# A change to a kernel

A Trainium2 kernel in Tile for eight cores. Each change is traced through the code before it is run; then its result is given, and at the end why.

## The inputs

From the reference program:

~~~python
D_MODEL = 2048
BATCH = 1
SEQ = 256
DEPTH = 1
ATTN_WIDTH = D_MODEL // 2
CONV_WIDTH = D_MODEL - ATTN_WIDTH
HEAD_DIM = 128
N_HEADS = ATTN_WIDTH // HEAD_DIM
IN_COLS = 3 * ATTN_WIDTH + 2 * CONV_WIDTH
BLOCK = 256
TOP_BLOCKS = 3
Q_CHUNK = 16
CONV_K = 31
N_BUCKETS = 32
MAX_DISTANCE = 128
N_GROUPS = 4
EXPERTS_PER_GROUP = 8
N_EXPERTS = N_GROUPS * EXPERTS_PER_GROUP
EXPERT_TOP_K = 2
D_EXPERT = 256
PLE_DIM = 256
ALPHA = (2 * DEPTH) ** 0.25
BETA = (8 * DEPTH) ** -0.25
LN_EPS = 1e-5
kernel_name = "hymba_moba_conformer_hmoe_deepnorm"
_drawn_inputs = setup_float32
def setup_float32(seed: int = 0) -> dict:
    key = jax.random.key(0)
    ks = jax.random.split(key, 24)
    f32 = jnp.float32
    nrm = lambda k, shape, s: jax.random.normal(k, shape, f32) * s
    return {
        "x": nrm(ks[0], (BATCH, SEQ, D_MODEL), 1.0),
        "p": nrm(ks[1], (DEPTH, BATCH, SEQ, PLE_DIM), 1.0),
        "w_in": nrm(ks[2], (DEPTH, D_MODEL, IN_COLS), D_MODEL ** -0.5),
        "conv_w": nrm(ks[3], (DEPTH, CONV_K, CONV_WIDTH), CONV_K ** -0.5),
        "conv_b": nrm(ks[4], (DEPTH, CONV_WIDTH), 0.02),
        "conv_ln_g": 1.0 + nrm(ks[5], (DEPTH, CONV_WIDTH), 0.02),
        "conv_ln_b": nrm(ks[6], (DEPTH, CONV_WIDTH), 0.02),
        "w_out": nrm(ks[7], (DEPTH, ATTN_WIDTH + CONV_WIDTH, D_MODEL), BETA * D_MODEL ** -0.5),
        "rel_bias": nrm(ks[8], (N_BUCKETS, N_HEADS), 0.5),
        "ln1_g": 1.0 + nrm(ks[9], (DEPTH, D_MODEL), 0.02),
        "ln1_b": nrm(ks[10], (DEPTH, D_MODEL), 0.02),
        "router_g_w": nrm(ks[11], (DEPTH, D_MODEL, N_GROUPS), D_MODEL ** -0.5),
        "router_g_b": nrm(ks[12], (DEPTH, N_GROUPS), 0.01),
        "router_e_w": nrm(ks[13], (DEPTH, D_MODEL, N_EXPERTS), D_MODEL ** -0.5),
        "router_e_b": nrm(ks[14], (DEPTH, N_EXPERTS), 0.01),
        "expert_w_gu": nrm(ks[15], (DEPTH, N_EXPERTS, D_MODEL, 2 * D_EXPERT), D_MODEL ** -0.5),
        "expert_w_down": nrm(ks[16], (DEPTH, N_EXPERTS, D_EXPERT, D_MODEL), BETA * D_EXPERT ** -0.5),
        "ln2_g": 1.0 + nrm(ks[17], (DEPTH, D_MODEL), 0.02),
        "ln2_b": nrm(ks[18], (DEPTH, D_MODEL), 0.02),
        "ple_w": nrm(ks[19], (DEPTH, PLE_DIM, D_MODEL), 0.5 * PLE_DIM ** -0.5),
        "ple_gate_w": nrm(ks[20], (DEPTH, D_MODEL, D_MODEL), D_MODEL ** -0.5),
    }
def setup_float32(seed=0):
    import zlib
    import numpy as np
    out = dict(_drawn_inputs(seed))
    spreads = {}
    factors = {'conv_b': 3.532,
     'conv_ln_g': 6.003,
     'conv_ln_b': 5.896,
     'router_g_b': 6.491,
     'router_e_b': 5.383,
     'ln2_g': 2.909,
     'ln2_b': 2.928}
    for name, (base, spread) in spreads.items():
        noise = np.random.default_rng([zlib.crc32(name.encode()), seed]).standard_normal(out[name].shape)
        drawn = base * np.exp(spread * noise) if base else spread * noise
        out[name] = __import__('jax').numpy.asarray(drawn.astype(out[name].dtype))
    for name, factor in factors.items():
        out[name] = (out[name] * factor).astype(out[name].dtype)
    return out
def setup_inputs():
    return {k: jnp.asarray(v).astype(jnp.bfloat16) for k, v in setup_float32(0).items()}
~~~

## The kernel

This version passes the check below.

~~~python
import math
import numpy as np
from concourse import mybir
import concourse.bass as bass
BF = mybir.dt.bfloat16
F32 = mybir.dt.float32
I32 = mybir.dt.int32
ALU = mybir.AluOpType
ACT = mybir.ActivationFunctionType
AX = mybir.AxisListType.X
MESH = ("core_a", "core_b", "hbm")
GROUPS = [list(range(8))]
ALPHA = 2.0 ** 0.25
EPS = 1e-5
NEG = -1e30
CAP = 64
def input_shard_spec():
    return {
        "conv_w": (None, None, MESH),
        "conv_b": (None, MESH),
        "conv_ln_g": (None, MESH),
        "conv_ln_b": (None, MESH),
        "rel_bias": (None, MESH),
        "expert_w_gu": (None, MESH, None, None),
        "expert_w_down": (None, MESH, None, None),
        "ple_w": (None, None, MESH),
        "ple_gate_w": (None, None, MESH),
    }
def _bucket_onehot():
    n_b, max_d = 32, 128
    x = np.arange(384)
    r = 255 - x
    n = np.maximum(r, 0)
    half = n_b // 2
    nf = np.maximum(n, half).astype(np.float32)
    large = half + (np.log(nf / np.float32(half)) / np.float32(math.log(max_d / half)) * np.float32(n_b - half)).astype(np.int32)
    large = np.minimum(large, n_b - 1)
    b = np.where(n < half, n, large)
    oh = np.zeros((33, 384), np.float32)
    for i in range(384):
        if r[i] >= 0:
            oh[b[i], i] = 1.0
        else:
            oh[32, i] = 1.0
    return oh
def kernel(tc, ins, outs):
    nc = tc.nc
    V, S, T, G = nc.vector, nc.scalar, nc.tensor, nc.gpsimd
    onehot_dram = nc.inline_tensor(_bucket_onehot(), name="bucket_onehot")
    sync_dep = mybir.DependencyInfo(mybir.DependencyClass.Sync, mybir.DependencyReason.DATA)
    def send(cc, k, out, in_, **pattern):
        inc = cc.remote_dma_broadcast_einops(out, in_, remote_sem=cc.sems[k], **pattern)
        cc.wait_inc(cc.sems[k], inc, acquire=[out])
    with (
        tc.sbuf_pool(name="w", bufs=1) as wp,
        tc.sbuf_pool(name="c", bufs=1) as cp,
        tc.sbuf_pool(name="a", bufs=1) as ap,
        tc.sbuf_pool(name="t", bufs=4) as tp_,
        tc.sbuf_pool(name="b", bufs=5) as bp,
        tc.psum_pool(name="ps_mm", bufs=4) as pmm,
        tc.psum_pool(name="ps_sm", bufs=1) as psm,
        tc.psum_pool(name="ps_wm", bufs=1) as pwm,
        tc.psum_pool(name="ps_tp", bufs=2) as ptp,
    ):
        pid = nc.sync.partition_id()
        def rstd_of(mean, msq, n, nm):
            v = ap.tile([128, n], F32, name=nm + "_v")
            V.tensor_tensor(v[:], mean, mean, op=ALU.mult)
            V.tensor_tensor(v[:], msq, v[:], op=ALU.subtract)
            V.tensor_scalar(v[:], v[:], 0.0, EPS, op0=ALU.max, op1=ALU.add)
            r = ap.tile([128, n], F32, name=nm + "_r")
            G.tensor_tensor(r[:], v[:], nhalf[:, 0:n], op=ALU.pow)
            return r
        wsrc = cp.tile([128, 512], BF, name="wsrc")
        V.memset(wsrc[:], 0.0)
        wps_ = pwm.tile([128, 512], F32, name="wm")
        def keep_clock(n, after=None, w=512):
            if after is None:
                for _ in range(n):
                    T.matmul(wps_[:, 0:w], wsrc[:, 0:128], wsrc[:, 0:w], start=True, stop=True)
            else:
                with tc.issue_after(after.ins):
                    for _ in range(n):
                        T.matmul(wps_[:, 0:w], wsrc[:, 0:128], wsrc[:, 0:w], start=True, stop=True)
        diag = bp.tile([128, 31, 128], BF, name="diag", tag="big")
        x = bp.tile([128, 2, 2048], BF, name="x", tag="big")
        paced = []
        def stream(out, in_, depth=3):
            d = nc.sync.dma_start(out=out, in_=in_)
            if len(paced) >= depth:
                tc.add_manual_dep(d.ins, paced[-depth].ins.name, sync_dep, reason="pace the weight stream")
            paced.append(d)
            return d
        relb = cp.tile([33, 1], BF, name="relb")
        V.memset(relb[:], NEG)
        S.dma_start(out=relb[0:32, :], in_=ins["rel_bias"][:, :])
        oh_f = cp.tile([33, 384], F32, name="oh_f")
        S.dma_start(out=oh_f[:], in_=onehot_dram[:])
        cstk = cp.tile([34, 128], BF, name="cstk")
        S.dma_start(out=cstk[0:31, :], in_=ins["conv_w"][0])
        S.dma_start(out=cstk[31:32, :], in_=ins["conv_b"][:, :])
        S.dma_start(out=cstk[32:33, :], in_=ins["conv_ln_g"][:, :])
        S.dma_start(out=cstk[33:34, :], in_=ins["conv_ln_b"][:, :])
        for c in range(4):
            nc.sync.dma_start(
                out=x[:, :, c * 512:(c + 1) * 512],
                in_=ins["x"][0, :, c * 512:(c + 1) * 512].rearrange("(i p) f -> p i f", p=128),
            )
        wi = wp.tile([128, 5, 16, 128], BF, name="wi", tag="wi")
        for j in (4, 3, 0, 1, 2):
            src = ins["w_in"][0, :, bass.ds(pid * 128 + j * 1024, 128)].rearrange("(k p) c -> p k c", p=128)
            for kh in range(2):
                stream(wi[:, j, kh * 8:kh * 8 + 8], src[:, kh * 8:kh * 8 + 8])
        wo = wp.tile([128, 2, 2048], BF, name="wo", tag="wo")
        for r in (1, 0):
            stream(wo[:, r, :], ins["w_out"][0, bass.ds(pid * 128 + r * 1024, 128), :])
        xown = ap.tile([128, 2, 256], BF, name="xown")
        for i in range(2):
            nc.sync.dma_start(
                out=xown[:, i, :],
                in_=ins["x"][0, bass.ds(pid * 16 + i * 128, 16), :].rearrange("a (q n) -> q a n", q=8),
            )
        lnp = {}
        def load_ln(nm):
            t = cp.tile([128, 256], BF, name=nm + "_t")
            src = ins[nm][0]
            nc.sync.dma_start(out=t[:], in_=bass.AP(tensor=src.tensor, offset=src.offset, ap=[[256, 8], [0, 16], [1, 256]]))
            lnp[nm] = t
        load_ln("ln1_g")
        load_ln("ln1_b")
        wrg = cp.tile([128, 8, 8], BF, name="wrg")
        nc.sync.dma_start(out=wrg[:], in_=ins["router_g_w"][0].rearrange("(q f h) e -> f q (h e)", q=8, h=2))
        wre = cp.tile([128, 8, 64], BF, name="wre")
        nc.sync.dma_start(out=wre[:], in_=ins["router_e_w"][0].rearrange("(q f h) e -> f q (h e)", q=8, h=2))
        rb = cp.tile([32, 36], BF, name="rb")
        nc.sync.dma_start(out=rb[:, 0:4], in_=ins["router_g_b"][0].partition_broadcast(32))
        nc.sync.dma_start(out=rb[:, 4:36], in_=ins["router_e_b"][0].partition_broadcast(32))
        wgu = []
        def load_gu(j):
            g = wp.tile([128, 16, 512], BF, name=f"wgu{j}", tag="wi" if j == 3 else f"wgu{j}")
            src = ins["expert_w_gu"][0, j].rearrange("(k p) c -> p k c", p=128)
            for k in range(8):
                stream(g[:, k * 2:(k + 1) * 2, :], src[:, k * 2:(k + 1) * 2, :])
            wgu.append(g)
        for j in range(3):
            load_gu(j)
        idb = cp.tile([128, 128], BF, name="idb")
        G.memset(idb[:], 1.0)
        G.affine_select(out=idb[:], in_=idb[:], pattern=[[-1, 128]], compare_op=ALU.is_equal, fill=0.0, base=0, channel_multiplier=1)
        idf = cp.tile([128, 128], F32, name="idf")
        V.tensor_copy(idf[:], idb[:])
        flip = cp.tile([128, 128], BF, name="flip")
        G.memset(flip[:], 1.0)
        G.affine_select(out=flip[:], in_=flip[:], pattern=[[1, 128]], compare_op=ALU.is_equal, fill=0.0, base=-127, channel_multiplier=1)
        upper = cp.tile([128, 128], BF, name="upper")
        G.memset(upper[:], 1.0)
        G.affine_select(out=upper[:], in_=upper[:], pattern=[[1, 128]], compare_op=ALU.is_gt, fill=0.0, base=0, channel_multiplier=-1)
        ones_b = cp.tile([128, 128], BF, name="ones_b")
        G.memset(ones_b[:], 1.0)
        ft = cp.tile([16, 8, 16], BF, name="ft")
        G.memset(ft[:], 1.0)
        G.affine_select(out=ft[:], in_=ft[:], pattern=[[0, 8], [1, 16]], compare_op=ALU.is_equal, fill=0.0, base=0, channel_multiplier=-1)
        nhalf = cp.tile([128, 2], F32, name="nhalf")
        G.memset(nhalf[:], -0.5)
        ones_f = cp.tile([128, 1], F32, name="ones_f")
        G.memset(ones_f[:], 1.0)
        ones128 = cp.tile([128, 128], F32, name="ones128")
        G.memset(ones128[:], 1.0)
        mean8 = cp.tile([8, 128], F32, name="mean8")
        G.memset(mean8[:], 1.0 / 1024.0)
        iota_i = cp.tile([128, CAP], I32, name="iota_i")
        G.iota(iota_i[:], pattern=[[1, CAP]], base=0, channel_multiplier=0)
        iota_f = cp.tile([128, CAP], F32, name="iota_f")
        G.tensor_copy(iota_f[:], iota_i[:])
        oh_b = cp.tile([33, 384], BF, name="oh_b")
        G.tensor_copy(oh_b[:], oh_f[:])
        cps = ptp.tile([128, 128], BF, name="tp")
        T.transpose(cps[:, 0:34], cstk[:], idb[0:34, 0:34])
        cpar = cp.tile([128, 34], F32, name="cpar")
        V.tensor_copy(cpar[:], cps[:, 0:34])
        cparh = cp.tile([128, 34], F32, name="cparh")
        V.tensor_scalar(cparh[:], cpar[:], 0.5, None, op0=ALU.mult)
        for k in range(20):
            G.tensor_scalar(diag[:, k, :], idb[:], cparh[:, k:k + 1], None, op0=ALU.mult)
        bps = psm.tile([128, 512], F32, name="sm")
        T.matmul(bps[0:1, 0:384], relb[:], oh_b[:], start=True, stop=True)
        rv = cp.tile([1, 384], BF, name="rv")
        V.tensor_copy(rv[:], bps[0:1, 0:384])
        hank = cp.tile([128, 256], BF, name="hank")
        rva = rv[:]
        S.dma_start(out=hank[:], in_=bass.AP(tensor=rva.tensor, offset=rva.offset, ap=[list(rva.ap[0]), [1, 128], [1, 256]]))
        xT = bp.tile([128, 16, 256], BF, name="xT", tag="big")
        for c in range(4):
            tp = ptp.tile([128, 4, 256], BF, name="tp")
            for kk in range(4):
                for i in range(2):
                    k = c * 4 + kk
                    T.transpose(tp[:, kk, i * 128:(i + 1) * 128], x[:, i, k * 128:(k + 1) * 128], idb[:])
            (V.tensor_copy if c % 2 == 0 else S.copy)(xT[:, c * 4:(c + 1) * 4, :], tp[:])
        keep_clock(16)
        st_r = ap.tile([8, 512], F32, name="st_r")
        cw = ap.tile([128, 2, 4], F32, name="cw")
        mixr = bp.tile([128, 8, 512], BF, name="mixr", tag="big")
        H = bp.tile([128, 8, 2, 256], BF, name="H", tag="big")
        with tc.collective(replica_groups=GROUPS, shared_outs=[st_r[:], mixr[:], H[:], cw[:]], sems=4) as ca:
            for k in range(20, 31):
                V.tensor_scalar(diag[:, k, :], idb[:], cparh[:, k:k + 1], None, op0=ALU.mult)
            def projT(j):
                ps = pmm.tile([128, 512], F32, name="mm")
                for k in range(16):
                    T.matmul(ps[:, 0:256], wi[:, j, k, :], xT[:, k, :], start=k == 0, stop=k == 15)
                return ps
            gps = projT(4)
            th = tp_.tile([128, 256], F32, name="th", tag="t1k")
            S.activation(th[:], gps[:, 0:256], ACT.Tanh, scale=0.5)
            aps = projT(3)
            upad = ap.tile([128, 288], BF, name="upad")
            V.memset(upad[:, 0:30], 0.0)
            V.scalar_tensor_tensor(upad[:, 30:286], th[:], 1.0, aps[:, 0:256], op0=ALU.add, op1=ALU.mult)
            qps = projT(0)
            qT = ap.tile([128, 256], BF, name="qT")
            S.activation(qT[:], qps[:, 0:256], ACT.Copy, scale=128.0 ** -0.5)
            kps = projT(1)
            kT = ap.tile([128, 256], BF, name="kT")
            V.tensor_copy(kT[:], kps[:, 0:256])
            yps = pmm.tile([128, 512], F32, name="mm")
            for k in range(31):
                T.matmul(yps[:, 0:256], diag[:, k, :], upad[:, k:k + 256], start=k == 0, stop=k == 30)
            yq = tp_.tile([128, 2, 256], F32, name="yq", tag="t2k")
            S.activation(yq[:, 0, :], yps[:, 0:256], ACT.Identity, bias=cpar[:, 31:32])
            S.activation(yq[:, 1, :], yps[:, 0:256], ACT.Square, bias=cpar[:, 31:32])
            stp = psm.tile([128, 512], F32, name="sm")
            T.matmul(stp[0:1, :], ones_f[:], yq[:].rearrange("p a b -> p (a b)"), start=True, stop=True)
            st_s = tp_.tile([1, 512], F32, name="st_s", tag="t2k")
            V.tensor_copy(st_s[:], stp[0:1, :])
            send(ca, 0, st_r[:], st_s[:], repeat="R p f -> S (R p) f")
            vps = pmm.tile([128, 512], F32, name="mm")
            for i in range(2):
                for k in range(16):
                    last_mm = T.matmul(vps[:, i * 128:(i + 1) * 128], xT[:, k, i * 128:(i + 1) * 128], wi[:, 2, k, :], start=k == 0, stop=k == 15)
            vt = ap.tile([128, 2, 128], BF, name="vt")
            V.tensor_copy(vt[:].rearrange("p a b -> p (a b)"), vps[:, 0:256])
            probs = ap.tile([128, 2, 256], BF, name="probs")
            for i in range(2):
                w = 128 * (i + 1)
                sp = pmm.tile([128, 512], F32, name="mm")
                T.matmul(sp[:, 0:w], qT[:, i * 128:(i + 1) * 128], kT[:, 0:w], start=True, stop=False)
                T.matmul(sp[:, 0:w], flip[:], hank[:, 128 * (1 - i):128 * (1 - i) + w], start=False, stop=True)
                mx = ap.tile([128, 1], F32, name=f"mx{i}")
                V.tensor_reduce(mx[:], sp[:, 0:w], axis=AX, op=ALU.max, negate=True)
                pe = tp_.tile([128, 256], F32, name=f"pe{i}", tag="t1k")
                sm = ap.tile([128, 1], F32, name=f"smx{i}")
                S.activation(pe[:, 0:w], sp[:, 0:w], ACT.Exp, bias=mx[:], accum_out=sm[:])
                rs = ap.tile([128, 1], F32, name=f"rs{i}")
                V.reciprocal(rs[:], sm[:])
                V.tensor_scalar(probs[:, i, 0:w], pe[:, 0:w], rs[:], None, op0=ALU.mult)
            ptt = ptp.tile([128, 3, 128], BF, name="tp")
            for n, (i, jt) in enumerate(((0, 0), (1, 0), (1, 1))):
                T.transpose(ptt[:, n, :], probs[:, i, jt * 128:(jt + 1) * 128], idb[:])
            pTt = ap.tile([128, 3, 128], BF, name="pTt")
            V.tensor_copy(pTt[:], ptt[:])
            ops_ = pmm.tile([128, 512], F32, name="mm")
            T.matmul(ops_[:, 0:128], vt[:, 0, :], pTt[:, 0, :], start=True, stop=True)
            T.matmul(ops_[:, 128:256], vt[:, 0, :], pTt[:, 1, :], start=True, stop=False)
            T.matmul(ops_[:, 128:256], vt[:, 1, :], pTt[:, 2, :], start=False, stop=True)
            catT = ap.tile([128, 2, 256], BF, name="catT")
            V.tensor_copy(catT[:, 0, :], ops_[:, 0:256])
            stb = psm.tile([128, 512], F32, name="sm")
            for i in range(2):
                for c in range(2):
                    T.matmul(stb[:, i * 2 + c:i * 2 + c + 1], st_r[:, c * 256 + i * 128:c * 256 + (i + 1) * 128], mean8[:, 0:1], start=True, stop=True)
            cst = ap.tile([128, 2, 2], F32, name="cst")
            V.tensor_copy(cst[:].rearrange("p i c -> p (i c)"), stb[:, 0:4])
            crs = rstd_of(cst[:, :, 0], cst[:, :, 1], 2, "cv")
            dg = tp_.tile([128, 2, 2, 128], F32, name="dg", tag="t2k")
            bst = psm.tile([128, 512], F32, name="sm")
            for i in range(2):
                V.tensor_scalar(dg[:, 0, i, :], idf[:], cst[:, i, 0:1], None, op0=ALU.mult)
                V.tensor_scalar(dg[:, 1, i, :], idf[:], crs[:, i:i + 1], None, op0=ALU.mult)
            T.matmul(bst[:], ones128[:], dg[:].rearrange("p c i t -> p (c i t)"), start=True, stop=True)
            yc = tp_.tile([128, 256], F32, name="yc", tag="t1k")
            V.tensor_tensor(yc[:], yq[:, 0, :], bst[:, 0:256], op=ALU.subtract)
            V.tensor_tensor(yc[:], yc[:], bst[:, 256:512], op=ALU.mult)
            V.tensor_scalar(yc[:], yc[:], cparh[:, 32:33], cparh[:, 33:34], op0=ALU.mult, op1=ALU.add)
            yt = tp_.tile([128, 256], F32, name="yt", tag="t1k")
            S.activation(yt[:], yc[:], ACT.Tanh)
            V.scalar_tensor_tensor(catT[:, 1, :], yt[:], 1.0, yc[:], op0=ALU.add, op1=ALU.mult)
            mixs = bp.tile([128, 8, 2, 256], BF, name="mixs", tag="big")
            n_ev = 0
            for i in range(2):
                for nb in range(4):
                    ps = pmm.tile([128, 512], F32, name="mm")
                    for r in range(2):
                        mix_mm = T.matmul(ps[:], catT[:, r, i * 128:(i + 1) * 128], wo[:, r, nb * 512:(nb + 1) * 512], start=r == 0, stop=r == 1)
                    (V.tensor_copy if n_ev % 2 == 0 else S.copy)(mixs[:, nb * 2:nb * 2 + 2, i, :], ps[:].rearrange("p (q n) -> p q n", q=2))
                    n_ev += 1
            keep_clock(60, last_mm, 256)
            load_gu(3)
            wdn = wp.tile([128, 8, 2048], BF, name="wdn")
            srd = ins["expert_w_down"][0].rearrange("j (k p) c -> p (j k) c", p=128)
            for nb in range(4):
                for jp in range(4):
                    stream(wdn[:, jp * 2:jp * 2 + 2, nb * 512:(nb + 1) * 512], srd[:, jp * 2:jp * 2 + 2, nb * 512:(nb + 1) * 512])
            send(ca, 1, mixr[:], mixs[:].rearrange("p q i n -> p q (i n)"), rearrange="R (S a) q f -> S (q a) R f", sizes={"a": 16, "q": 8})
            bps_ = psm.tile([128, 512], F32, name="sm")
            T.matmul(bps_[:, 0:128], ft[:].rearrange("p q a -> p (q a)"), ft[:].rearrange("p q a -> p (q a)"), start=True, stop=True)
            blk = cp.tile([128, 128], F32, name="blk")
            V.tensor_scalar(blk[:], bps_[:, 0:128], 1.0 / 2048.0, None, op0=ALU.mult)
            def stats_of(recv, resid, nm, prev_mm):
                ps = pmm.tile([128, 512], F32, name="mm")
                for r in range(8):
                    mm = T.matmul(ps[:], idb[:], recv[:, r, :], start=r == 0, stop=r == 7)
                keep_clock(16, prev_mm)
                st = ap.tile([128, 4], F32, name=nm + "st")
                z = tp_.tile([128, 2, 256], F32, name=nm + "z", tag="t2k")
                sq = tp_.tile([128, 2, 256], F32, name=nm + "sq", tag="t2k")
                for i in range(2):
                    V.scalar_tensor_tensor(z[:, i, :], resid[:, i, :], ALPHA, ps[:, i * 256:(i + 1) * 256], op0=ALU.mult, op1=ALU.add, accum_out=st[:, i:i + 1])
                    S.activation(sq[:, i, :], z[:, i, :], ACT.Square, accum_out=st[:, 2 + i:3 + i])
                sps = psm.tile([128, 512], F32, name="sm")
                T.matmul(sps[:, 0:4], blk[:], st[:], start=True, stop=True)
                ms = ap.tile([128, 4], F32, name=nm + "ms")
                V.tensor_copy(ms[:], sps[:, 0:4])
                return z, ms, mm
            h = ap.tile([128, 2, 256], F32, name="h")
            hb = ap.tile([128, 2, 256], BF, name="hb")
            z1, ms1, l1_mm = stats_of(mixr, xown, "l1", mix_mm)
            r1 = rstd_of(ms1[:, 0:2], ms1[:, 2:4], 2, "l1")
            for i in range(2):
                V.tensor_scalar(z1[:, i, :], z1[:, i, :], ms1[:, i:i + 1], r1[:, i:i + 1], op0=ALU.subtract, op1=ALU.mult)
                (V if i == 0 else G).tensor_tensor(z1[:, i, :], z1[:, i, :], lnp["ln1_g"][:], op=ALU.mult)
                (V if i == 0 else G).tensor_tensor(hb[:, i, :], z1[:, i, :], lnp["ln1_b"][:], op=ALU.add)
            hlo = ap.tile([128, 2, 256], BF, name="hlo")
            for i in range(2):
                V.tensor_tensor(h[:, i, :], z1[:, i, :], lnp["ln1_b"][:], op=ALU.add)
                V.tensor_tensor(hlo[:, i, :], h[:, i, :], hb[:, i, :], op=ALU.subtract)
            send(ca, 2, H[:].rearrange("p q i n -> p q (i n)"), hb[:].rearrange("p i n -> p (i n)"), repeat="R (q a) f -> S (R a) q f", sizes={"a": 16, "q": 8})
            wrb = cp.tile([128, 16, 36], BF, name="wrb")
            G.tensor_copy(wrb[:, :, 0:4], wrg[:].rearrange("p q (h e) -> p (q h) e", h=2))
            G.tensor_copy(wrb[:, :, 4:36], wre[:].rearrange("p q (h e) -> p (q h) e", h=2))
            hTs = []
            for src, nm in ((hb, "hi"), (hlo, "lo")):
                hps = ptp.tile([128, 512], BF, name="tp")
                for i in range(2):
                    for hf in range(2):
                        c = hf * 2 + i
                        T.transpose(hps[:, c * 128:(c + 1) * 128], src[:, i, hf::2], idb[:])
                hT = ap.tile([128, 2, 8, 2, 16], BF, name="hT" + nm)
                for hf in range(2):
                    (S.copy if hf == 0 else V.tensor_copy)(hT[:, hf].rearrange("p q i a -> p i q a"), hps[:, hf * 256:(hf + 1) * 256].rearrange("p (i q a) -> p i q a", i=2, q=8))
                hTs.append(hT)
            lps = psm.tile([128, 512], F32, name="sm")
            n_mm = 0
            for hT in hTs:
                for q in range(8):
                    for hf in range(2):
                        r_mm = T.matmul(lps[0:32, 0:36], hT[:, hf, q].rearrange("p i a -> p (i a)"), wrb[:, q * 2 + hf, :], start=n_mm == 0, stop=n_mm == 31)
                        n_mm += 1
            keep_clock(60, l1_mm, 128)
            lg = ap.tile([32, 36], F32, name="lg")
            V.tensor_tensor(lg[:], lps[0:32, 0:36], rb[:], op=ALU.add)
            gm = ap.tile([32, 1], F32, name="gm")
            V.tensor_reduce(gm[:], lg[:, 0:4], axis=AX, op=ALU.max)
            ngm = ap.tile([32, 1], F32, name="ngm")
            V.tensor_scalar(ngm[:], gm[:], -1.0, None, op0=ALU.mult)
            eg = ap.tile([32, 4], F32, name="eg")
            sg = ap.tile([32, 1], F32, name="sg")
            S.activation(eg[:], lg[:, 0:4], ACT.Exp, bias=ngm[:], accum_out=sg[:])
            gneg = ap.tile([32, 4], F32, name="gneg")
            V.tensor_scalar(gneg[:], lg[:, 0:4], gm[:], NEG, op0=ALU.is_lt, op1=ALU.mult)
            le = ap.tile([32, 4, 8], F32, name="le")
            V.tensor_tensor(le[:], lg[:, 4:36].rearrange("p (g e) -> p g e", g=4), gneg[:].unsqueeze(2).broadcast_to([32, 4, 8]), op=ALU.add)
            le2 = le[:].rearrange("p g e -> p (g e)")
            t8 = ap.tile([32, 8], F32, name="t8")
            V.max(t8[:], le2)
            ee = ap.tile([32, 1], F32, name="ee")
            S.activation(ee[:], t8[:, 0:1], ACT.Exp, scale=-1.0, bias=t8[:, 1:2])
            den = ap.tile([32, 1], F32, name="den")
            V.scalar_tensor_tensor(den[:], ee[:], 1.0, sg[:], op0=ALU.add, op1=ALU.mult)
            w12 = ap.tile([32, 2], F32, name="w12")
            V.reciprocal(w12[:, 0:1], den[:])
            V.tensor_tensor(w12[:, 1:2], w12[:, 0:1], ee[:], op=ALU.mult)
            c1 = ap.tile([32, 32], F32, name="c1")
            V.tensor_scalar(c1[:], le2, t8[:, 0:1], w12[:, 0:1], op0=ALU.is_equal, op1=ALU.mult)
            c2 = ap.tile([32, 32], F32, name="c2")
            V.tensor_scalar(c2[:], le2, t8[:, 1:2], w12[:, 1:2], op0=ALU.is_equal, op1=ALU.mult)
            V.tensor_tensor(c1[:], c1[:], c2[:], op=ALU.add)
            send(ca, 3, cw[:], c1[:], rearrange="R (i a) (S j) -> S (R a) i j", sizes={"i": 2, "a": 16, "j": 4})
        msk = ap.tile([128, 2, 4], BF, name="msk")
        V.tensor_scalar(msk[:], cw[:], 0.0, None, op0=ALU.is_gt)
        cps2 = psm.tile([128, 512], F32, name="sm")
        T.matmul(cps2[:, 0:4], upper[:], msk[:, 0, :], start=True, stop=True)
        T.matmul(cps2[:, 4:8], upper[:], msk[:, 1, :], start=True, stop=False)
        T.matmul(cps2[:, 4:8], ones_b[:], msk[:, 0, :], start=False, stop=True)
        pos = ap.tile([128, 8], F32, name="pos")
        V.scalar_tensor_tensor(pos[:], cps2[:, 0:8], 1.0, msk[:].rearrange("p i j -> p (i j)"), op0=ALU.add, op1=ALU.mult)
        V.tensor_scalar(pos[:], pos[:], -1.0, None, op0=ALU.add)
        P = ap.tile([128, 8, CAP], BF, name="P")
        for i in range(2):
            V.tensor_tensor(P[:, i * 4:i * 4 + 4], pos[:, i * 4:i * 4 + 4].unsqueeze(2).broadcast_to([128, 4, CAP]), iota_f[:].unsqueeze(1).broadcast_to([128, 4, CAP]), op=ALU.is_equal)
        PW = ap.tile([128, 8, CAP], F32, name="PW")
        G.tensor_tensor(PW[:], P[:], cw[:].rearrange("p i j -> p (i j)").unsqueeze(2).broadcast_to([128, 8, CAP]), op=ALU.mult)
        def Pi(t, i, st):
            return t[:, i * 4 + st * 2:i * 4 + st * 2 + 2, :].rearrange("p j s -> p (j s)")
        def Pall(t, i):
            return t[:, i * 4:(i + 1) * 4, :].rearrange("p j s -> p (j s)")
        xg = bp.tile([128, 16, 256], BF, name="xg", tag="big")
        for kb in range(8):
            ps = pmm.tile([128, 512], F32, name="mm")
            for kk in range(2):
                k = kb * 2 + kk
                for i in range(2):
                    T.matmul(ps[:, kk * 256:(kk + 1) * 256], H[:, k // 2, i, (k % 2) * 128:(k % 2 + 1) * 128], Pall(P, i), start=i == 0, stop=i == 1)
            (V.tensor_copy if kb % 2 == 0 else S.copy)(xg[:, kb * 2:(kb + 1) * 2, :].rearrange("p k s -> p (k s)"), ps[:])
        keep_clock(32, r_mm)
        wps = psm.tile([128, 512], F32, name="sm")
        for st in range(2):
            for i in range(2):
                T.matmul(wps[:, st:st + 1], Pi(PW, i, st), ones_f[:], start=i == 0, stop=i == 1)
        wslot = ap.tile([128, 2], F32, name="wslot")
        V.tensor_scalar(wslot[:], wps[:, 0:2], 0.5, None, op0=ALU.mult)
        tps = ptp.tile([128, 4, 128], BF, name="tp")
        for st in range(2):
            for i in range(2):
                T.transpose(tps[:, st * 2 + i, :], Pi(P, i, st), idb[:])
        PT = ap.tile([128, 4, 128], BF, name="PT")
        V.tensor_copy(PT[:], tps[:])
        load_ln("ln2_g")
        load_ln("ln2_b")
        wg = wp.tile([128, 16, 256], BF, name="wg", tag="wo")
        srg = ins["ple_gate_w"][0].rearrange("(k p) c -> p k c", p=128)
        for k in range(4):
            stream(wg[:, k * 4:(k + 1) * 4, :], srg[:, k * 4:(k + 1) * 4, :])
        wple = wp.tile([128, 2, 256], BF, name="wple")
        nc.sync.dma_start(out=wple[:], in_=ins["ple_w"][0].rearrange("(k p) c -> p k c", p=128))
        pt_in = ap.tile([128, 2, 256], BF, name="pt_in")
        nc.sync.dma_start(out=pt_in[:], in_=ins["p"][0, 0].rearrange("(i p) f -> p i f", p=128))
        gst = ap.tile([32, 128], BF, name="gst")
        nc.sync.dma_start(out=gst[0:16, :], in_=ins["ln2_g"][0].rearrange("(k p) -> k p", p=128))
        nc.sync.dma_start(out=gst[16:32, :], in_=ins["ln2_b"][0].rearrange("(k p) -> k p", p=128))
        gtp = ptp.tile([128, 32], BF, name="tp")
        T.transpose(gtp[:], gst[:], idb[0:32, 0:32])
        gcol = cp.tile([128, 32], F32, name="gcol")
        V.tensor_copy(gcol[:], gtp[:])
        yb = bp.tile([128, 2, 4, 512], BF, name="yb", tag="big")
        fs = bp.tile([128, 8, 2, 256], BF, name="fs", tag="big")
        acts = []
        for j in range(4):
            gp = pmm.tile([128, 4, CAP], F32, name="mm")
            for ft_ in range(4):
                for k in range(16):
                    T.matmul(gp[:, ft_, :], wgu[j][:, k, ft_ * 128:(ft_ + 1) * 128], xg[:, k, j * CAP:(j + 1) * CAP], start=k == 0, stop=k == 15)
            ath = ap.tile([128, 2, CAP], F32, name=f"ath{j}")
            S.activation(ath[:], gp[:, 0:2, :], ACT.Tanh, scale=0.5)
            av = ap.tile([128, 2, CAP], F32, name=f"av{j}")
            V.scalar_tensor_tensor(av[:], ath[:], 1.0, gp[:, 0:2, :], op0=ALU.add, op1=ALU.mult)
            at = ap.tile([128, 2, CAP], BF, name=f"at{j}")
            V.tensor_tensor(at[:], av[:], gp[:, 2:4, :], op=ALU.mult)
            acts.append(at)
        fr = bp.tile([128, 8, 512], BF, name="fr", tag="big")
        gT = bp.tile([128, 2, 8, 256], BF, name="gT", tag="big")
        h2c = ap.tile([128, 2, 256], BF, name="h2c")
        rst = ap.tile([128, 2], F32, name="rst")
        of = bp.tile([128, 2, 8, 256], BF, name="of", tag="big")
        with tc.collective(replica_groups=GROUPS, shared_outs=[fr[:], gT[:], h2c[:], of[:], rst[:]], sems=10) as cb:
            for nb in range(4):
                for st in range(2):
                    ps = pmm.tile([128, 512], F32, name="mm")
                    for jj in range(2):
                        j = st * 2 + jj
                        for k in range(2):
                            T.matmul(ps[jj * CAP:(jj + 1) * CAP, :], acts[j][:, k, :], wdn[:, j * 2 + k, nb * 512:(nb + 1) * 512], start=k == 0, stop=k == 1, tile_position=(0, jj * CAP))
                    if st == 0:
                        V.tensor_scalar(yb[:, st, nb, :], ps[:], wslot[:, st:st + 1], None, op0=ALU.mult)
                    else:
                        S.activation(yb[:, st, nb, :], ps[:], ACT.Copy, scale=wslot[:, st:st + 1])
                for i in range(2):
                    ps = pmm.tile([128, 512], F32, name="mm")
                    for st in range(2):
                        f_mm = T.matmul(ps[:], PT[:, st * 2 + i, :], yb[:, st, nb, :], start=st == 0, stop=st == 1)
                    (V.tensor_copy if i == 0 else S.copy)(fs[:, nb * 2:nb * 2 + 2, i, :], ps[:].rearrange("p (q n) -> p q n", q=2))
                send(cb, nb, fr[nb * 32:(nb + 1) * 32], fs[:, nb * 2:nb * 2 + 2].rearrange("p q i n -> p q (i n)"), rearrange="R (S a) q f -> S (q a) R f", sizes={"a": 16, "q": 2})
            gcb = cp.tile([128, 32], BF, name="gcb")
            V.tensor_copy(gcb[:], gtp[:])
            cbp = psm.tile([128, 512], F32, name="sm")
            for k in range(16):
                T.matmul(cbp[:, 0:256], gcb[:, 16 + k:17 + k].broadcast_to([128, 128]), wg[:, k, :], start=k == 0, stop=k == 15)
            cbc = ap.tile([128, 256], F32, name="cbc")
            S.copy(cbc[:], cbp[:, 0:256])
            for k in range(16):
                V.tensor_scalar(wg[:, k, :], wg[:, k, :], gcol[:, k:k + 1], None, op0=ALU.mult)
            z2, ms2, l2_mm = stats_of(fr, h, "l2", f_mm)
            zc = ap.tile([128, 2, 256], BF, name="zc")
            h2T = ap.tile([128, 2, 16, 2, 8], BF, name="h2T")
            for i in range(2):
                V.tensor_scalar(zc[:, i, :], z2[:, i, :], ms2[:, i:i + 1], None, op0=ALU.subtract)
                tp2 = ptp.tile([128, 2, 128], BF, name="tp")
                for hf in range(2):
                    T.transpose(tp2[:, hf, :], zc[:, i, hf * 128:(hf + 1) * 128], idb[:])
                S.copy(h2T[:, i].rearrange("p a h q -> p h q a"), tp2[:].rearrange("p h (q a) -> p h q a", q=8))
                send(cb, 4 + i, gT[:, i], h2T[:, i].rearrange("p a h q -> p (a h q)"), repeat="R p f -> S p R f")
            r2 = rstd_of(ms2[:, 0:2], ms2[:, 2:4], 2, "l2")
            send(cb, 9, rst[:], r2[0:16, :], repeat="R a i -> S (R a) i")
            h2b = ap.tile([128, 2, 256], BF, name="h2b")
            for i in range(2):
                V.tensor_scalar(z2[:, i, :], z2[:, i, :], ms2[:, i:i + 1], r2[:, i:i + 1], op0=ALU.subtract, op1=ALU.mult)
                V.tensor_tensor(z2[:, i, :], z2[:, i, :], lnp["ln2_g"][:], op=ALU.mult)
                V.tensor_tensor(h2b[:, i, :], z2[:, i, :], lnp["ln2_b"][:], op=ALU.add)
            send(cb, 6, h2c[:].rearrange("p i n -> p (i n)"), h2b[:].rearrange("p i n -> p (i n)"), rearrange="R (S a) f -> S (R a) f", sizes={"a": 16})
            pT = ap.tile([128, 2, 256], BF, name="pT")
            pps = ptp.tile([128, 2, 256], BF, name="tp")
            for i in range(2):
                for k in range(2):
                    T.transpose(pps[:, k, i * 128:(i + 1) * 128], pt_in[:, i, k * 128:(k + 1) * 128], idb[:])
            S.copy(pT[:], pps[:])
            pwp = psm.tile([128, 512], F32, name="sm")
            for i in range(2):
                for k in range(2):
                    T.matmul(pwp[:, i * 256:(i + 1) * 256], pT[:, k, i * 128:(i + 1) * 128], wple[:, k, :], start=k == 0, stop=k == 1)
            pw = tp_.tile([128, 2, 256], F32, name="pw", tag="t2k")
            S.activation(pw[:].rearrange("p i n -> p (i n)"), pwp[:], ACT.Copy, scale=0.5)
            osb = ap.tile([128, 2, 256], BF, name="osb")
            for i in range(2):
                gv = gT[:, i].rearrange("p r (a h q) -> p (r a) h q", h=2, q=8)
                ps = pmm.tile([128, 512], F32, name="mm")
                for k in range(16):
                    T.matmul(ps[:, 0:256], gv[:, :, k % 2, k // 2], wg[:, k, :], start=k == 0, stop=k == 15)
                if i == 0:
                    keep_clock(60, l2_mm, 128)
                tg = tp_.tile([128, 256], F32, name=f"tg{i}", tag="t1k")
                V.scalar_tensor_tensor(tg[:], ps[:, 0:256], rst[:, i:i + 1], cbc[:], op0=ALU.mult, op1=ALU.add)
                S.activation(tg[:], tg[:], ACT.Tanh, scale=0.5)
                V.scalar_tensor_tensor(tg[:], tg[:], 1.0, pw[:, i, :], op0=ALU.add, op1=ALU.mult)
                V.tensor_tensor(osb[:, i, :], tg[:], h2c[:, i, :], op=ALU.add)
                send(cb, 7 + i, of[:, i], osb[:, i, :], repeat="R p n -> S p R n")
                nc.sync.dma_start(out=outs[0][0, i * 128:(i + 1) * 128, :], in_=of[:, i].rearrange("p r n -> p (r n)"))
~~~

## The check

Each version is built for the chip and then run in the instruction-level simulator with its race detector on. The run must end, and the outputs must be finite and agree with the reference within bounds. A version can fail by a data race, a semaphore race, a deadlock, NaN or inf, wrong values, a read of memory that it has not written, or a refusal by the build. The simulator fills memory that was never written with NaN and refuses most reads of bytes that still belong to an earlier tile. Tile gives a tile its slot at its first write; tiles of one tag take their slots in the order in which the code first writes them, while other ready work may be reordered; a deadlock over slots is found when the kernel is built.

## Change 1, to the kernel above

~~~diff
--- before.py
+++ after.py
@@ -392,39 +392,86 @@
         T.matmul(cps2[:, 0:4], upper[:], msk[:, 0, :], start=True, stop=True)
         T.matmul(cps2[:, 4:8], upper[:], msk[:, 1, :], start=True, stop=False)
         T.matmul(cps2[:, 4:8], ones_b[:], msk[:, 0, :], start=False, stop=True)
+        T.matmul(cps2[:, 8:12], ones_b[:], msk[:, 0, :], start=True, stop=False)
+        T.matmul(cps2[:, 8:12], ones_b[:], msk[:, 1, :], start=False, stop=True)
         pos = ap.tile([128, 8], F32, name="pos")
         V.scalar_tensor_tensor(pos[:], cps2[:, 0:8], 1.0, msk[:].rearrange("p i j -> p (i j)"), op0=ALU.add, op1=ALU.mult)
         V.tensor_scalar(pos[:], pos[:], -1.0, None, op0=ALU.add)
+        most = ap.tile([1, 1], F32, name="most")
+        V.tensor_reduce(most[:], cps2[0:1, 8:12], axis=AX, op=ALU.max)
+        most_i = ap.tile([1, 1], I32, name="most_i")
+        V.tensor_copy(most_i[:], most[:])
         P = ap.tile([128, 8, CAP], BF, name="P")
-        for i in range(2):
-            V.tensor_tensor(P[:, i * 4:i * 4 + 4], pos[:, i * 4:i * 4 + 4].unsqueeze(2).broadcast_to([128, 4, CAP]), iota_f[:].unsqueeze(1).broadcast_to([128, 4, CAP]), op=ALU.is_equal)
         PW = ap.tile([128, 8, CAP], F32, name="PW")
-        G.tensor_tensor(PW[:], P[:], cw[:].rearrange("p i j -> p (i j)").unsqueeze(2).broadcast_to([128, 8, CAP]), op=ALU.mult)
+        xg = bp.tile([128, 16, 256], BF, name="xg", tag="big")
+        fx = bp.tile([128, 8, 2, 256], BF, name="fx", tag="big")
+        G.memset(fx[:], 0.0)
+        yb = bp.tile([128, 2, 4, 512], BF, name="yb", tag="big")
+        fs = bp.tile([128, 8, 2, 256], BF, name="fs", tag="big")
+        wslot = ap.tile([128, 2], F32, name="wslot")
+        PT = ap.tile([128, 4, 128], BF, name="PT")
+        aths = [ap.tile([128, 2, CAP], F32, name=f"ath{j}") for j in range(4)]
+        avs = [ap.tile([128, 2, CAP], F32, name=f"av{j}") for j in range(4)]
+        acts = [ap.tile([128, 2, CAP], BF, name=f"at{j}") for j in range(4)]
         def Pi(t, i, st):
             return t[:, i * 4 + st * 2:i * 4 + st * 2 + 2, :].rearrange("p j s -> p (j s)")
         def Pall(t, i):
             return t[:, i * 4:(i + 1) * 4, :].rearrange("p j s -> p (j s)")
-        xg = bp.tile([128, 16, 256], BF, name="xg", tag="big")
-        for kb in range(8):
-            ps = pmm.tile([128, 512], F32, name="mm")
-            for kk in range(2):
-                k = kb * 2 + kk
+        def gate_up(fill):
+            for i in range(2):
+                V.tensor_tensor(P[:, i * 4:i * 4 + 4], pos[:, i * 4:i * 4 + 4].unsqueeze(2).broadcast_to([128, 4, CAP]), iota_f[:].unsqueeze(1).broadcast_to([128, 4, CAP]), op=ALU.is_equal)
+            G.tensor_tensor(PW[:], P[:], cw[:].rearrange("p i j -> p (i j)").unsqueeze(2).broadcast_to([128, 8, CAP]), op=ALU.mult)
+            for kb in range(8):
+                ps = pmm.tile([128, 512], F32, name="mm")
+                for kk in range(2):
+                    k = kb * 2 + kk
+                    for i in range(2):
+                        T.matmul(ps[:, kk * 256:(kk + 1) * 256], H[:, k // 2, i, (k % 2) * 128:(k % 2 + 1) * 128], Pall(P, i), start=i == 0, stop=i == 1)
+                (V.tensor_copy if kb % 2 == 0 else S.copy)(xg[:, kb * 2:(kb + 1) * 2, :].rearrange("p k s -> p (k s)"), ps[:])
+            if fill:
+                keep_clock(56, r_mm, 128)
+            wps = psm.tile([128, 512], F32, name="sm")
+            for st in range(2):
                 for i in range(2):
-                    T.matmul(ps[:, kk * 256:(kk + 1) * 256], H[:, k // 2, i, (k % 2) * 128:(k % 2 + 1) * 128], Pall(P, i), start=i == 0, stop=i == 1)
-            (V.tensor_copy if kb % 2 == 0 else S.copy)(xg[:, kb * 2:(kb + 1) * 2, :].rearrange("p k s -> p (k s)"), ps[:])
-        keep_clock(32, r_mm)
-        wps = psm.tile([128, 512], F32, name="sm")
-        for st in range(2):
-            for i in range(2):
-                T.matmul(wps[:, st:st + 1], Pi(PW, i, st), ones_f[:], start=i == 0, stop=i == 1)
-        wslot = ap.tile([128, 2], F32, name="wslot")
-        V.tensor_scalar(wslot[:], wps[:, 0:2], 0.5, None, op0=ALU.mult)
-        tps = ptp.tile([128, 4, 128], BF, name="tp")
-        for st in range(2):
-            for i in range(2):
-                T.transpose(tps[:, st * 2 + i, :], Pi(P, i, st), idb[:])
-        PT = ap.tile([128, 4, 128], BF, name="PT")
-        V.tensor_copy(PT[:], tps[:])
+                    T.matmul(wps[:, st:st + 1], Pi(PW, i, st), ones_f[:], start=i == 0, stop=i == 1)
+            V.tensor_scalar(wslot[:], wps[:, 0:2], 0.5, None, op0=ALU.mult)
+            tps = ptp.tile([128, 4, 128], BF, name="tp")
+            for st in range(2):
+                for i in range(2):
+                    T.transpose(tps[:, st * 2 + i, :], Pi(P, i, st), idb[:])
+            V.tensor_copy(PT[:], tps[:])
+            for j in range(4):
+                gp = pmm.tile([128, 4, CAP], F32, name="mm")
+                for ft_ in range(4):
+                    for k in range(16):
+                        T.matmul(gp[:, ft_, :], wgu[j][:, k, ft_ * 128:(ft_ + 1) * 128], xg[:, k, j * CAP:(j + 1) * CAP], start=k == 0, stop=k == 15)
+                S.activation(aths[j][:], gp[:, 0:2, :], ACT.Tanh, scale=0.5)
+                V.scalar_tensor_tensor(avs[j][:], aths[j][:], 1.0, gp[:, 0:2, :], op0=ALU.add, op1=ALU.mult)
+                V.tensor_tensor(acts[j][:], avs[j][:], gp[:, 2:4, :], op=ALU.mult)
+        def down(nb, emit):
+            for st in range(2):
+                ps = pmm.tile([128, 512], F32, name="mm")
+                for jj in range(2):
+                    j = st * 2 + jj
+                    for k in range(2):
+                        T.matmul(ps[jj * CAP:(jj + 1) * CAP, :], acts[j][:, k, :], wdn[:, j * 2 + k, nb * 512:(nb + 1) * 512], start=k == 0, stop=k == 1, tile_position=(0, jj * CAP))
+                S.activation(yb[:, st, nb, :], ps[:], ACT.Copy, scale=wslot[:, st:st + 1])
+            for i in range(2):
+                ps = pmm.tile([128, 512], F32, name="mm")
+                for st in range(2):
+                    mm = T.matmul(ps[:], PT[:, st * 2 + i, :], yb[:, st, nb, :], start=st == 0, stop=st == 1)
+                add = fx[:, nb * 2:nb * 2 + 2, i, :]
+                V.tensor_tensor((fs if emit else fx)[:, nb * 2:nb * 2 + 2, i, :], ps[:].rearrange("p (q n) -> p q n", q=2), add, op=ALU.add)
+            return mm
+        most_v = nc.values_load(most_i[:], engines=[mybir.EngineType.PE, mybir.EngineType.DVE, mybir.EngineType.Activation, mybir.EngineType.Pool], min_val=0, max_val=256)
+        with tc.If(most_v > CAP):
+            for extra in range(1, 256 // CAP):
+                V.tensor_scalar(pos[:], pos[:], -float(CAP), None, op0=ALU.add)
+                gate_up(False)
+                for nb in range(4):
+                    down(nb, False)
+            V.tensor_scalar(pos[:], pos[:], 256.0 - CAP, None, op0=ALU.add)
+        gate_up(False)
         load_ln("ln2_g")
         load_ln("ln2_b")
         wg = wp.tile([128, 16, 256], BF, name="wg", tag="wo")
@@ -442,21 +489,6 @@
         T.transpose(gtp[:], gst[:], idb[0:32, 0:32])
         gcol = cp.tile([128, 32], F32, name="gcol")
         V.tensor_copy(gcol[:], gtp[:])
-        yb = bp.tile([128, 2, 4, 512], BF, name="yb", tag="big")
-        fs = bp.tile([128, 8, 2, 256], BF, name="fs", tag="big")
-        acts = []
-        for j in range(4):
-            gp = pmm.tile([128, 4, CAP], F32, name="mm")
-            for ft_ in range(4):
-                for k in range(16):
-                    T.matmul(gp[:, ft_, :], wgu[j][:, k, ft_ * 128:(ft_ + 1) * 128], xg[:, k, j * CAP:(j + 1) * CAP], start=k == 0, stop=k == 15)
-            ath = ap.tile([128, 2, CAP], F32, name=f"ath{j}")
-            S.activation(ath[:], gp[:, 0:2, :], ACT.Tanh, scale=0.5)
-            av = ap.tile([128, 2, CAP], F32, name=f"av{j}")
-            V.scalar_tensor_tensor(av[:], ath[:], 1.0, gp[:, 0:2, :], op0=ALU.add, op1=ALU.mult)
-            at = ap.tile([128, 2, CAP], BF, name=f"at{j}")
-            V.tensor_tensor(at[:], av[:], gp[:, 2:4, :], op=ALU.mult)
-            acts.append(at)
         fr = bp.tile([128, 8, 512], BF, name="fr", tag="big")
         gT = bp.tile([128, 2, 8, 256], BF, name="gT", tag="big")
         h2c = ap.tile([128, 2, 256], BF, name="h2c")
@@ -464,21 +496,7 @@
         of = bp.tile([128, 2, 8, 256], BF, name="of", tag="big")
         with tc.collective(replica_groups=GROUPS, shared_outs=[fr[:], gT[:], h2c[:], of[:], rst[:]], sems=10) as cb:
             for nb in range(4):
-                for st in range(2):
-                    ps = pmm.tile([128, 512], F32, name="mm")
-                    for jj in range(2):
-                        j = st * 2 + jj
-                        for k in range(2):
-                            T.matmul(ps[jj * CAP:(jj + 1) * CAP, :], acts[j][:, k, :], wdn[:, j * 2 + k, nb * 512:(nb + 1) * 512], start=k == 0, stop=k == 1, tile_position=(0, jj * CAP))
-                    if st == 0:
-                        V.tensor_scalar(yb[:, st, nb, :], ps[:], wslot[:, st:st + 1], None, op0=ALU.mult)
-                    else:
-                        S.activation(yb[:, st, nb, :], ps[:], ACT.Copy, scale=wslot[:, st:st + 1])
-                for i in range(2):
-                    ps = pmm.tile([128, 512], F32, name="mm")
-                    for st in range(2):
-                        f_mm = T.matmul(ps[:], PT[:, st * 2 + i, :], yb[:, st, nb, :], start=st == 0, stop=st == 1)
-                    (V.tensor_copy if i == 0 else S.copy)(fs[:, nb * 2:nb * 2 + 2, i, :], ps[:].rearrange("p (q n) -> p q n", q=2))
+                f_mm = down(nb, True)
                 send(cb, nb, fr[nb * 32:(nb + 1) * 32], fs[:, nb * 2:nb * 2 + 2].rearrange("p q i n -> p q (i n)"), rearrange="R (S a) q f -> S (q a) R f", sizes={"a": 16, "q": 2})
             gcb = cp.tile([128, 32], BF, name="gcb")
             V.tensor_copy(gcb[:], gtp[:])
~~~

### Trace

**1. Hunks in order.**
- Hunk 1a adds two matmuls into `cps2[:, 8:12]` (pool `ps_sm`, one bank).
- Hunk 1b adds `most` and `most_i`, each [1,1], in pool `a`.
- Hunk 1c declares `xg`, `fx`, `yb`, `fs` (tag `big`, `bufs=5`) before use. `fx` is new, with a `G.memset`. `wslot`, `PT`, `aths`, `avs` and `acts` are declared up front.
- Hunk 1d moves gather, gate and up work into `gate_up(fill)`, and down work into `down(nb, emit)`.
- Hunk 1e adds `values_load` on PE, DVE, Activation and Pool, a `tc.If(most_v > CAP)` with three extra passes, then `gate_up(False)`. The old `keep_clock(32, r_mm)` is no longer issued.
- Hunk 2 removes the old `yb`, `fs` and `acts` code before the collective `cb`.
- Hunk 3 replaces the down loop in `cb` with `f_mm = down(nb, True)`. The evacuation is now a VectorE add of `fx`.

**2. The count matmuls.** Does the third `start=True` in the `cps2` bank damage columns 0:8? The Trainium skill's PSUM page says a first matmul clears written bits over the bank, not data. Columns 0:4 and 4:8 have had their last accumulation by then. Columns 8:12 get start=True then start=False, with nothing between, so the second adds. Column 8+j holds expert j's token count in every partition. Closed.

**3. The branch value.** `V.tensor_reduce(most[:], cps2[0:1, 8:12], ...)` reads one PSUM operand and writes SBUF. `V.tensor_copy(most_i[:], most[:])` converts an exact small integer to I32. The largest possible count is 256, within `max_val=256`. The load follows the write of `most_i` in code. The four named engines are those that issue work inside the If: PE matmuls, DVE and ACT ops, and Pool for `PW`. No DMA and no send lies inside, so a branch that differs between cores skips no peer's increment. Closed.

**4. `pos` in the extra passes.** An unselected token has pos -1, and a selected one has 0 to 255. Pass 1 subtracts 64, pass 2 reaches -128, pass 3 reaches -192. Unselected values stay negative and never equal the iota 0..63. Afterwards `256.0 - CAP` = 192 restores them. With the branch not taken, `pos` is unchanged. Both paths reach `gate_up(False)` with the same positions.

**5. First writes and reads when the branch is skipped.** `xg` is fully written by eight kb steps of 512 columns in the outer `gate_up`. `P`, `PW`, `wslot`, `PT` and `acts[j]` are rewritten there too. `yb[:, st, nb, :]` is written in `down` before the PT matmul reads it. `fx` is covered by the memset, so the add reads 0.0. No unwritten read appears.

**6. The new operands.** `V.tensor_tensor(fs..., ps..., add, op=ALU.add)` has one PSUM input and one SBUF input; the PSUM page allows at most one tensor input from PSUM. The shapes are [128,2,256] on all three. In the extra passes output and second input are the same view of `fx`, element on element. GpSimd touches only SBUF (`fx`, `P`, `cw`, `PW`). `S.activation(..., scale=wslot[...])` for st=0 uses the form that st=1 used before. Pool `a` grows by two [1,1] tiles, so no space sum is needed.

**7. The dropped clock work.** `keep_clock` writes only `wps_`, which nothing reads. Omitting it removes no wait that carries data. Closed.

**8. Slots of tag `big`, before the change.** There are five. `diag`, `x`, `xT`, `mixr`, `H` and `mixs` come first. At `cb` the needed tiles are `fr`, `gT`, `of` (its shared outputs) plus `yb` and `fs`. `H` and `xg` have had their last read before `cb` opens, because all four `acts` are complete ahead of it. So `fr`, `gT`, `of`, `yb`, `fs` make exactly five. It fits even when the three shared outputs hold slots from the collective's entry.

**9. Slots of tag `big`, after the change.** The first writes run as follows.
- `fx` by `G.memset`, ahead of the If.
- `xg` by `gate_up` inside the If, then `yb` by `down(nb, False)` inside the If.
- At this point the live tiles are `H`, `fx`, `xg`, `yb`: four of five.
- The outer `gate_up` is the last reader of `H` and `xg`, so both can be released, leaving `fx` and `yb` held.

`yb` stays held because `down(nb, True)` writes and reads it in `cb`. `fx` stays held because `add = fx[:, nb * 2:nb * 2 + 2, i, :]` is read up to nb=3.

**10. Who needs slots at `cb`?** `shared_outs=[fr[:], gT[:], h2c[:], of[:], rst[:]]` is handed over at entry. Peers write into these buffers by remote DMA, so a core has to own them before it announces that it is ready. If the entry takes them, `fr`, `gT`, `of` join `fx` and `yb`: 3 + 2 = 5, and all slots are full.

The next first write is `fs` in `down(0, True)`, i=0. It needs a sixth slot. Candidates for release:
- `yb`: last read by the PT matmuls at nb=3.
- `fx`: last read by the add at nb=3, i=1, which itself writes `fs`.
- `fr`: read by `stats_of` after `send(cb, 3, ...)`, which reads `fs`.
- `gT`: read in the gate loop, after `stats_of`.
- `of`: read by the last output DMA.

The adds that write `fs` drain the `mm` PSUM tiles; with `bufs=4` later `down` trips cannot go on without them. Every release therefore lies behind a write of `fs`. That is a cycle.

**11. Can the order escape the cycle?** Suppose shared outputs got slots only at their sends. Then the order is `fs`, `fr`, `gT`, `of`. `fx`, `yb`, `fs`, `fr` take four, `gT` the fifth, and `of` waits for `fx` or `yb`, which are done by nb=3. That would fit. The code of `tc.collective` is not printed, so the point of acquisition is not certain.

The passing code bears on it. With slots taken at the sends, step 8's tiles would need fewer than five: `yb` ends before `gT` is first received. Five slots are exactly what entry-time acquisition needs. The shared tiles are also all declared just before the `with`, `of` included, although its first send is the eighth of ten in code order.

**12. The first collective as a cross-check.** At its entry `x` is dead after the transposes, `diag` and `xT` are live, and `mixr` and `H` are acquired. That is four live tiles, with one slot over for `mixs`. Entry-time acquisition is consistent there too.

**13. Weighing.** Arithmetic, operands, branch value and initialization all close. The one open fault is the sixth live `big` tile. `fx` lives from before the If to the last `down`, and with `yb`, `fs`, `fr`, `gT` and `of` that makes six for five slots. A slot cycle is reported when the kernel is built, before any data effect. The forecast is a deadlock over tag `big` at `fs`; the remaining doubt is when the collective acquires its shared outputs.

Verdict before the run: it deadlocks (chance of passing: 30 in 100).

### Result

The version deadlocked.

~~~text
concourse.bass_interp.DeadlockException: Deadlock detected!
Tile fs_893 (needed by I-2548, InstTensorTensor from kernel.py::464) is waiting for a slot of tag 'big' of pool 'b' (bufs=5); all of that tag's slots are held by fr_2526, fx_890, gT_2527, of_2530, yb_892.
Tile mm_2577 (needed by I-2578, InstMatmult from kernel.py::457) is waiting for a slot of tag 'mm' (without tag= or offset=, a tile's tag is its name) of pool 'ps_mm' (bufs=4); all of that tag's slots are held by mm_2545, mm_2549, mm_2567, mm_2571.
If the tiles on a line above must be live at the same time, raise bufs= for their tag or give some of them another tag.
Core 0, ins I-2553, InstRemoteDMABroadcastHostgenTriggerAnt from kernel.py::52 deadlocked waiting for instruction I-2548, InstTensorTensor from kernel.py::464 to complete in instruction I-2553
Core 0, ins I-2553, InstRemoteDMABroadcastHostgenTriggerAnt from kernel.py::52 deadlocked waiting for instruction I-2552, InstTensorTensor from kernel.py::464 to complete in instruction I-2553
Core 0, ins I-2554, InstRemoteWaitInc from kernel.py::53 deadlocked waiting for instruction I-2553, InstRemoteDMABroadcastHostgenTriggerAnt from kernel.py::52 to complete in instruction I-2554
Core 0, ins I-2575, InstRemoteDMABroadcastHostgenTriggerAnt from kernel.py::52 deadlocked waiting for instruction I-2554, InstRemoteWaitInc from kernel.py::53 to start in instruction I-2575
Core 0, ins I-2576, InstRemoteWaitInc from kernel.py::53 deadlocked waiting for instruction I-2575, InstRemoteDMABroadcastHostgenTriggerAnt from kernel.py::52 to complete in instruction I-2576
Core 0, ins I-2579, InstMatmult from kernel.py::457 deadlocked waiting for instruction I-2578, InstMatmult from kernel.py::457 to start in instruction I-2579
Core 0, ins I-2580, InstMatmult from kernel.py::457 deadlocked waiting for instruction I-2579, InstMatmult from concourse/kerne
~~~

## Trying a fix

Steps 9 and 10 found this fault: fs_893, wanted by I-2548, is the sixth live tile of tag 'big' (bufs=5) beside fr_2526, fx_890, gT_2527, of_2530 and yb_892. The repair must save one slot; summing and sending in fx does so without space.

~~~diff
--- before.py
+++ after.py
@@ -408,5 +408,4 @@
         G.memset(fx[:], 0.0)
         yb = bp.tile([128, 2, 4, 512], BF, name="yb", tag="big")
-        fs = bp.tile([128, 8, 2, 256], BF, name="fs", tag="big")
         wslot = ap.tile([128, 2], F32, name="wslot")
         PT = ap.tile([128, 4, 128], BF, name="PT")
@@ -449,5 +448,5 @@
                 V.scalar_tensor_tensor(avs[j][:], aths[j][:], 1.0, gp[:, 0:2, :], op0=ALU.add, op1=ALU.mult)
                 V.tensor_tensor(acts[j][:], avs[j][:], gp[:, 2:4, :], op=ALU.mult)
-        def down(nb, emit):
+        def down(nb):
             for st in range(2):
                 ps = pmm.tile([128, 512], F32, name="mm")
@@ -462,5 +461,5 @@
                     mm = T.matmul(ps[:], PT[:, st * 2 + i, :], yb[:, st, nb, :], start=st == 0, stop=st == 1)
                 add = fx[:, nb * 2:nb * 2 + 2, i, :]
-                V.tensor_tensor((fs if emit else fx)[:, nb * 2:nb * 2 + 2, i, :], ps[:].rearrange("p (q n) -> p q n", q=2), add, op=ALU.add)
+                V.tensor_tensor(add, ps[:].rearrange("p (q n) -> p q n", q=2), add, op=ALU.add)
             return mm
         most_v = nc.values_load(most_i[:], engines=[mybir.EngineType.PE, mybir.EngineType.DVE, mybir.EngineType.Activation, mybir.EngineType.Pool], min_val=0, max_val=256)
@@ -470,5 +469,5 @@
                 gate_up(False)
                 for nb in range(4):
-                    down(nb, False)
+                    down(nb)
             V.tensor_scalar(pos[:], pos[:], 256.0 - CAP, None, op0=ALU.add)
         gate_up(False)
@@ -497,6 +496,6 @@
         with tc.collective(replica_groups=GROUPS, shared_outs=[fr[:], gT[:], h2c[:], of[:], rst[:]], sems=10) as cb:
             for nb in range(4):
-                f_mm = down(nb, True)
-                send(cb, nb, fr[nb * 32:(nb + 1) * 32], fs[:, nb * 2:nb * 2 + 2].rearrange("p q i n -> p q (i n)"), rearrange="R (S a) q f -> S (q a) R f", sizes={"a": 16, "q": 2})
+                f_mm = down(nb)
+                send(cb, nb, fr[nb * 32:(nb + 1) * 32], fx[:, nb * 2:nb * 2 + 2].rearrange("p q i n -> p q (i n)"), rearrange="R (S a) q f -> S (q a) R f", sizes={"a": 16, "q": 2})
             gcb = cp.tile([128, 32], BF, name="gcb")
             V.tensor_copy(gcb[:], gtp[:])
~~~

Inside cb only fx, yb, fr, gT and of hold 'big' slots: five of five. No add waits for a slot, so the mm tiles drain too. Each final slice of fx is summed once and then sent, and later nb trips write other slices, so no sum is doubled and no sent byte is rewritten. No space is added. What remains is a fault around the If or values_load that the deadlock hid. Chance of passing: 86 in 100.

The patched version passed the check.

The run confirms that five `big` slots suffice once the separate send buffer `fs` is gone; it does not show whether the `tc.If` arm was taken, and the patched version was not run on a chip. The patch cures the fault for the check and adds no wait; it gives up only `fx` as an untouched partial sum. "The repair must save one slot" is too strong: the message also offers a higher `bufs=` or another tag.

## Why change 1 failed

The deciding rule, that a tile waits while all `bufs` slots of its tag are held, is in the message. A slot is released only after all accesses of its tile. That shared outputs own slots before any send arrives is shown by the message's holder list.

Before the change there was no `fx`: `yb`, `fs`, `fr`, `gT` and `of` made exactly five.

On a chip. The build stops while the instructions are being ordered, so no program exists and nothing reaches a chip.

The trace in hindsight. Steps 9 and 10 decided it. The result settles step 11's open doubt, which rested on the unprinted code of `tc.collective`: `gT` and `of` hold slots while `fs` waits.

Step 11 is false in "its first send is the eighth of ten in code order": the sends on slots 0 to 3, 4, 5, 9 and 6 come before the one on slot 7, so the first send of `of` is the ninth. The forecast does not depend on that number. Step 12's count holds: `diag`, `xT`, `mixr` and `H` are four, and `x`, dead by then, leaves the fifth slot. The patched version has the same count at `cb` as the kernel before the change, with `fx` in the place of `fs`.

To carry over. When a change gives a tile of a shared tag a longer life or adds one, count at each first write the tiles of that tag that still hold slots, the `shared_outs` of an entered collective included. If they fill `bufs`, the write may wait; it deadlocks when no holder can be released before that write is done.
